# A change to a kernel

A Trainium2 kernel in raw Bass. Each change is traced through the code before it is run; then its result is given, and at the end why.

## The inputs

From the reference program:

~~~python
D_MODEL = 1024
BATCH = 1
SEQ = 512
DEPTH = 1
CONV_CH = D_MODEL // 2
CONV_WIDTH = 31
MLA_HEADS = 8
QK_NOPE = D_MODEL // 16
QK_ROPE = D_MODEL // 32
V_DIM = D_MODEL // 16
Q_LORA = 3 * D_MODEL // 8
KV_LORA = D_MODEL // 4
N_BRANCH = 2
IN_COLS = 2 * CONV_CH + Q_LORA + KV_LORA + QK_ROPE + N_BRANCH * D_MODEL
MEM_LEN = 256
X_HEADS = 4
X_HEAD_DIM = D_MODEL // 8
D_FF = 4 * D_MODEL
Q_BLOCK = 128
ROPE_THETA = 10000.0
EPS = 1e-6
CHUNK = 128
A_WIDTH = D_MODEL
A_GROUPS = 8
A_GROUP_DIM = A_WIDTH // A_GROUPS
N_HEADS = 16
HEAD_DIM = 64
B_WIDTH = N_HEADS * HEAD_DIM
DILATED_PATTERNS = ((128, 1), (512, 4), (2048, 16))
BLOCK = 128
N_BRANCHES = 2
NEG_INF = -1e30
IN_COLS_2 = 3 * A_WIDTH + 4 * B_WIDTH + N_BRANCHES * D_MODEL
_drawn_inputs = setup_inputs
def setup_inputs(seed=0):
    out = dict(first_inputs(seed))
    for name, value in second_inputs(seed + 1).items():
        if name != "x":
            out[name + "_2"] = value
    return out
def setup_inputs(seed=0):
    import zlib
    import numpy as np
    out = dict(_drawn_inputs(seed))
    spreads = {}
    factors = {'norm_mix_g': 6.6,
     'conv_b': 3.83,
     'conv_ln_g': 6.507,
     'conv_ln_b': 7.825,
     'q_norm_g': 8.0,
     'kv_norm_g': 8.0,
     'norm_xattn_g': 8.0,
     'norm_mem_g': 8.0,
     'norm_mlp_g': 8.065,
     'final_norm_g': 2.682,
     'b_s_2': 8.232,
     'g_v_2': 25.124}
    for name, (base, spread) in spreads.items():
        noise = np.random.default_rng([zlib.crc32(name.encode()), seed]).standard_normal(out[name].shape)
        drawn = base * np.exp(spread * noise) if base else spread * noise
        out[name] = __import__('jax').numpy.asarray(drawn.astype(out[name].dtype))
    for name, factor in factors.items():
        out[name] = (out[name] * factor).astype(out[name].dtype)
    return out
~~~

## The kernel

This version passes the check below. Parts that the changes do not touch are left out, as marked.

~~~python
from contextlib import ExitStack
import numpy as np
import concourse.bass as bass
from concourse import mybir
F32 = mybir.dt.float32
F32R = mybir.dt.float32r
I32 = mybir.dt.int32
ALU = mybir.AluOpType
ACT = mybir.ActivationFunctionType
AX_X = mybir.AxisListType.X
P = 128
S = 512
D = 1024
DT = D // P
QT = S // P
# ... lines 16 to 18 left out
TAPS = 31
PAD = TAPS - 1
HEADS = 8
NOPE, ROPE, VD = 64, 32, 64
# ... lines 23 to 25 left out
EPS = 1e-6
BIG = 1e30
PAIRS = 8
# ... lines 29 to 31 left out
CROSS_Q_SCALE = -float(XD ** -0.5)
DILATED_Q_SCALE = -0.125
VECS = [("norm_mix_g", 8), ("conv_b", 4), ("conv_ln_g", 4), ("conv_ln_b", 4), ("q_norm_g", 3), ("kv_norm_g", 2),
        ("norm_xattn_g", 8), ("norm_mem_g", 8), ("norm_mlp_g", 8), ("final_norm_g", 8), ("g_norm_2", 8),
        ("g_v_2", 8), ("g_final_2", 8)]
COL, NVEC = {}, 0
for _name, _n in VECS:
    COL[_name] = NVEC
# ... lines 40 to 54 stand in the diff
SQ0, SUMMED, _t, _s = {}, {}, 0, 0
for _name, _n in NORMS:
    SQ0[_name] = _t
    _t, _s = _t + _n, _s + (1 if _name in ADDED else _n)
    SUMMED[_name] = _s
ADD0, _t = {}, 0
for _name in ADDED:
    ADD0[_name], _t = _t, _t + dict(NORMS)[_name] - 1
SPLITS = [("mix", 8, 0), ("q", 3, 1), ("kv", 2, 1), ("xattn", 8, 0), ("mlp", 8, 0), ("raw", 8, 0),
# ... lines 64 to 78 left out
class Idx:
# ... lines 80 to 86 left out
    def v(self):
        return self.times(1)
# ... lines 89 to 91 left out
    def slot(self, m):
        assert self.per % m == 0
        return self.static % m
def build(nc, a, out):
    ctx = ExitStack()
    with ctx:
        def sem(name):
            return ctx.enter_context(nc.semaphore(name))
        def sb(name, shape, dt=F32, stack=ctx):
            return stack.enter_context(nc.sbuf_tensor(name, shape, dt))
        def bank(name):
            return ctx.enter_context(nc.psum_tensor(name, [P, 512], F32))
        lin = [bank("lin0"), bank("lin1")]
        sc = [bank("sc0"), bank("sc1"), bank("sc2")]
        tr = [bank("tr0"), bank("tr1")]
        ob = bank("ob")
        uh = sb("uh", [P, DT, S], F32R)
        ul = sb("ul", [P, DT, S], F32R)
# ... lines 110 to 141 left out
        vh = sb("vh", [P, DT, S], F32R, st)
        vl = sb("vl", [P, DT, S], F32R, st)
        av = sb("av", [P, PAIRS, S], stack=st)
# ... lines 145 to 148 left out
        wh = sb("wh", [P, 4, 1024], F32R)
        wl = sb("wl", [P, 4, 1024], F32R)
# ... lines 151 to 155 left out
        both = sb("both", [P, DT])
        taps = sb("taps", [P, CT * TAPS])
        consts = sb("consts", [P, NCONST])
        small = sb("small", [P, 80])
        logit = sb("logit", [P, 1280])
# ... lines 161 to 164 left out
        ta, tb, tc, td, te = (sb(n, [P, S]) for n in ("ta", "tb", "tc", "td", "te"))
        bias = sb("bias", [P, S])
# ... lines 167 to 171 left out
        std, rstd = small[:, 4:8], small[:, 8:12]
# ... lines 173 to 179 left out
        final_rstd, final_sq = small[:, 28:32], small[:, 60:64]
        st = ExitStack()
        acc = sb("acc", [P, CT, S], stack=st)
        otok = sb("otok", [P, QT, S], stack=st)
# ... lines 184 to 193 left out
        ya = sb("ya", [P, PAIRS, S])
        ybh, ybl = uh, ul
        otp = sb("otp", [P, QT, P])
        rbc = sb("rbc", [P, S])
        nlog = sb("nlog", [P, S])
        atok = sb("atok", [P, QT, P])
        cq = gates[:, 11:16, :]
        ws, bsb = ya[:, PAIRS - 1, 0:P], ya[:, PAIRS - 1, P:2 * P]
        mlp_scale = logit[:, 0:S]
# ... lines 203 to 208 stand in the diff
        sum_h, sum_x1, sum_gate, gate_sq = qt, kt, logit[:, S:2 * S], logit[:, 0:S]
        mem_landed, vecs_landed, taps_landed, consts_landed, pos_landed = (
            sem(n + "_landed") for n in ("mem", "vecs", "taps", "consts", "pos"))
        x_landed = [sem(f"x{q}_landed") for q in range(QT)]
        xsq_made, x_turned = sem("xsq_made"), sem("x_turned")
        x_std, x_rstd, xn_made = sem("x_std"), sem("x_rstd"), sem("xn_made")
        raw_landed = [sem("raw0_landed"), sem("raw1_landed")]
        swapped_landed, gating_landed = sem("swapped_landed"), sem("gating_landed")
        hi_made, lo_made = sem("hi_made"), sem("lo_made")
        chunk_entered = sem("chunk_entered")
# ... lines 219 to 226 left out
        std_made, rstd_made, diag_made, bc_ready = (sem(n) for n in ("std_made", "rstd_made", "diag_made", "bc_ready"))
# ... lines 228 to 239 left out
        m_made, m_high, m_low = sem("merged_made"), sem("merged_high"), sem("merged_low")
# ... lines 241 to 247 left out
        x1_made = sem("x1_made")
# ... lines 249 to 252 left out
        hsq_made, hsq_added, gsq_made, gsq_added = (sem(n) for n in ("hsq_made", "hsq_added", "gsq_made", "gsq_added"))
        xmin_made, mem_high, mem_low = sem("xmin_made"), sem("mem_high"), sem("mem_low")
        fin_scaled_vector, fin_scaled_scalar = sem("fin_scaled_vector"), sem("fin_scaled_scalar")
        sq_added, conv_added = sem("sq_added"), sem("conv_added")
        added_summed, gating_made = sem("added_summed"), sem("gating_made")
        gv_made, gvt_ready, atok_placed = sem("gv_made"), sem("gvt_ready"), sem("atok_placed")
        ws_masked, wst_ready, wst_placed = sem("ws_masked"), sem("wst_ready"), sem("wst_placed")
        mix_ready, mix_read, ya_made = sem("mix_ready"), sem("mix_read"), sem("ya_made")
# ... lines 261 to 267 stand in the diff
                eng.wait_ge(s, v)
        def now(eng, v):
            return v if isinstance(v, int) else eng.snap(eng.to_reg(v))
        def phase(name, per_c=0, per_j=0, i=None):
            return Idx(CHUNK0[name], per_c, i), Idx(JOB0[name], per_j, i)
        def col(name, k=0):
            return cols[:, COL[name] + k:COL[name] + k + 1]
        def evacuated(eng, j):
            eng.wait_ge(lin_freed[j.slot(2)], (j + 2).half())
# ... lines 277 to 283 left out
        BC_READ = {n: (u_made, NORMED0[n] + k) for n, k in (("q", 3), ("kv", 2))}
        BC_READ.update(conv=(y_norm, CT), mem=(mem_scaled, 1), mlp=(mlp_scaled, 1), second=(rbc_made, 1),
                       final=(x1_made, DT))
        NTOK = {"mem": MEM}
        WIDTH = {"q": QLORA, "kv": KVLORA, "conv": CONV}
        NTILES = dict(NORMS)
        SPLIT_TILES = {n: k for n, k, _ in SPLITS}
# ... lines 291 to 296 left out
        SCORES_AT = [1, 1, 2, 3]
# ... lines 298 to 300 left out
        def _(sp):
            def view(w):
                return w.rearrange("(k p) m -> p k m", p=P)
            def place(c, k, m):
                at = now(sp, (c + -1).v())
                if not isinstance(at, int):
                    sp.wait_ge(lo_made, 1)
                wait(sp, lo_made, at)
                return raw[:, c.slot(2), 0:k * m].rearrange("p (k m) -> p k m", k=k)
            def load(c, w, first, k, m):
                src = view(w)[:, :, bass.ds(now(sp, first), m)]
                sp.dma_start(place(c, k, m), src).then_inc(raw_landed[c.slot(2)], 16)
            def load_rope(c, w, first, rope, k):
                half = ROPE // 2
                src, second, front = (view(w)[:, :, bass.ds(now(sp, at), n)] for at, n in
                                      ((first, 96), (rope + half, half), (rope, half)))
                dst = place(c, k, P)
                sp.dma_start(dst[:, :, 0:96], src).then_inc(raw_landed[c.slot(2)], 16)
                sp.dma_start(dst[:, :, 96:96 + half], second).then_inc(swapped_landed, 16)
                sp.dma_start(dst[:, :, 96 + half:P], front).then_inc(swapped_landed, 16)
            def stream(name, w, first, k, m):
                with sp.Fori(0, COUNTS[name][0] // 4) as i:
                    c, _ = phase(name, 4, 0, i)
                    for n in range(4):
                        load(c + n, w, first + m * n + (m * 4) * i, k, m)
# ... lines 326 to 330 left out
            c, _ = phase("latent")
            for m in range(5):
                if m == 2:
                    sp.dma_start(crows[:], a["conv_w"][0]).then_inc(taps_landed, 16)
                    sp.dma_start(consts[:], a["shape_consts"]).then_inc(consts_landed, 16)
# ... lines 336 to 340 left out
            with sp.Fori(0, 2) as i:
                c, _ = phase("conv", 4, 0, i)
                for m in range(4):
                    load(c + m, w_in, (m % 2) * CONV + (m // 2) * P + (2 * P) * i, DT, P)
            with sp.Fori(0, HEADS) as i:
                c, _ = phase("heads", 4, 0, i)
# ... lines 347 to 352 left out
            c, _ = phase("w_out")
            for m in range(DT):
                if m == 2:
                    sp.wait_ge(m_made, DT)
                    sp.dma_start(memtok[:], a["mem"][0].rearrange("(q p) n -> p q n", p=P)).then_inc(mem_landed, 16)
                load(c + m, a["w_out"][0], P * m, DT, P)
            stream("xkv", a["w_xkv"][0], 0, DT, P)
            stream("xq", a["w_xq"][0], 0, DT, P)
            stream("xo", a["w_xo"][0], 0, 4, 256)
            for half in range(2):
                stream(f"up{half}", a["w_mlp1"][0], half * FF // 2, DT, P)
                with sp.Fori(0, 4) as i:
                    c, _ = phase(f"down{half}", 4, 0, i)
                    for m in range(4):
                        first = half * FF // 2 + (m % 2) * D
                        load(c + m, a["w_mlp2"][0][first:first + D, :], (m // 2) * P + (2 * P) * i, DT, P)
            stream("av", w_in2, D, DT, P)
            with sp.Fori(0, PAIRS) as i:
                c, _ = phase("pairs", 8, 0, i)
                for m, first in enumerate((3, 4, 5, 0, 2, 6, 7, 8)):
                    load(c + m, w_in2, first * D + P * i, DT, P)
                    if m == 3:
                        weights, biases = a["w_s_2"][0][i], a["b_s_2"][0][i].partition_broadcast(P)
                        sp.wait_ge(mix_read, i + 1)
                        sp.dma_start(ws, weights).then_inc(gating_landed, 16)
# ... lines 378 to 388 stand in the diff
            step(pool.memset(ident[:], 0.0))
            pool.affine_select(out=ident[:], in_=ident[:], compare_op=ALU.not_equal, fill=1.0, base=0,
                               pattern=[[-1, P]], channel_multiplier=1).then_inc(pool_made, 1)
            step(pool.memset(bias[:], 0.0))
            pool.affine_select(out=bias[:], in_=bias[:], compare_op=ALU.is_ge, fill=BIG, base=S - P,
                               pattern=[[-1, S]], channel_multiplier=1).then_inc(pool_made, 1)
            def add_squares(name):
                n = NTOK.get(name, S)
                for f in range(1, NTILES[name]):
                    s_ = SQ0[name] + f
                    pool.wait_ge(sq_made, s_ + 1)
                    wait(pool, sq_added, ADD0[name] + f - 1)
                    total = TOTAL.get(name, sq_total)[:, 0:n]
                    pool.tensor_tensor(total, total, SLOTS.get(name, (ta, tb))[s_ % 2][:, 0:n], ALU.add)\
                        .then_inc(sq_added, 1)
            add_squares("q")
            add_squares("kv")
            pool.wait_ge(tap_done, 2 * (TAPS + 1))
            pool.tensor_tensor(conv_total[:], acc[:, 0, :], acc[:, 1, :], ALU.add).then_inc(conv_added, 1)
            for t in range(2, CT):
                pool.wait_ge(tap_done, (t + 1) * (TAPS + 1))
                pool.wait_ge(conv_added, t - 1)
                pool.tensor_tensor(conv_total[:], conv_total[:], acc[:, t, :], ALU.add).then_inc(conv_added, 1)
# ... lines 412 to 418 left out
            add_squares("mlp")
            pool.wait_ge(table_made, 1)
            pool.affine_select(out=nlog[:], in_=nlog[:], compare_op=ALU.is_ge, fill=BIG, base=S - P,
                               pattern=[[-1, S]], channel_multiplier=1).then_inc(pool_made, 1)
            pool.wait_ge(std_made, NORM_NO["mlp"] + 1)
# ... lines 424 to 426 left out
            with pool.Fori(0, DT) as f:
                for n, (total, part) in enumerate(((sum_h, ta), (sum_x1, tb))):
                    pool.wait_ge(hsq_made, 2 * f + (n + 1))
                    pool.wait_ge(hsq_added, 2 * f + n + 1)
                    pool.tensor_tensor(total[:], total[:], part[:], ALU.add).then_inc(hsq_added, 1)
            pool.memset(sum_gate, 0.0).then_inc(sums_cleared, 1)
            pool.wait_ge(sums_cleared, 3)
            with pool.Fori(0, PAIRS) as f:
                pool.wait_ge(gsq_made, f + 1)
                pool.wait_ge(gsq_added, f + 1)
                pool.tensor_tensor(sum_gate, sum_gate, gate_sq, ALU.add).then_inc(gsq_added, 1)
            with pool.Fori(0, PAIRS) as i:
                at = now(pool, 32 * i + 32)
                pool.wait_ge(table_made, 1)
# ... lines 441 to 447 stand in the diff
                at = slice(k * w + m * P, k * w + (m + 1) * P)
                ins = pe.matmul(o, wh[:, slot, at], xh_, start=start, stop=False)
                if enter:
                    ins.then_inc(chunk_entered, 1)
                pe.matmul(o, wh[:, slot, at], xl_, start=False, stop=False)
                return pe.matmul(o, wl[:, slot, at], xh_, start=False, stop=stop)
            def open_job(j):
                wait(pe, lin_freed[j.slot(2)], j.half())
                return lin[j.slot(2)]
            def job(c, j, rows, xh_, xl_, n=S, before=None, between={}):
                o = open_job(j)[:, 0:n]
                wait(pe, lo_made, (c + 1).v())
                for k in range(rows):
                    if before is not None:
                        before(k)
                    if k in between:
                        between[k]()
                    ins = products(o, c.slot(4), k, 0, xh_[:, k, :], xl_[:, k, :], k == 0, k == rows - 1, P, k == 0)
                ins.then_inc(lin_ready, 1)
            def two_jobs(c, j, xh_, xl_, before=None):
                wait(pe, lo_made, (c + 1).v())
# ... lines 469 to 476 left out
            def tiles_of(sem_, base):
                return lambda k: pe.wait_ge(sem_, base + k + 1)
            def turn_tile(dst, src, n=QT, idt=ident):
                for q in range(n):
                    ins = pe.transpose(dst[:, q * P:(q + 1) * P], src(q), idt[:])
                return ins
            def sum_total(name):
                pe.wait_ge(std_made, NORM_NO[name])
                pe.wait_ge(sq_added, ADD0[name] + NTILES[name] - 1)
                for q in range(NTOK.get(name, S) // P):
                    ins = pe.matmul(tr[1][:, q:q + 1], TOTAL.get(name, sq_total)[:, q * P:(q + 1) * P], ones[:, 0:1],
                                    start=q == 0, stop=True, skip_group_check=True)
                ins.then_inc(sq_summed, 1)
            def broadcast(name):
                k = BC_NO[name]
                if k:
                    pe.wait_ge(*BC_READ[BROADCAST[k - 1]])
                pe.wait_ge(diag_made, k + 1)
                n = NTOK.get(name, S)
                pe.matmul(tr[0][:, 0:n], ones[:], te[:, 0:n], start=True, stop=True).then_inc(bc_ready, 1)
# ... lines 497 to 510 left out
            def scores_of_two(n0):
                wait(pe, logits_made, n0.times(4, 1))
                for q in range(QT):
                    for banks, rows, ready in ((FIRST, slice(0, 64), scores_ready),
# ... lines 515 to 518 left out
                        if q:
                            ins.then_inc(ready, 1)
# ... lines 521 to 557 left out
            pe.transpose(tr[0][:, 0:NVEC], vrows[0:NVEC, :], ident[0:NVEC, 0:NVEC]).then_inc(vec_ready, 1)
            pe.wait_ge(start_made, 1)
            def turn_normed(f):
                if f >= 3:
                    pe.wait_ge(u_low, f - 2)
                turn_tile(sc[f % 3], lambda q: xn[:, q, f * P:(f + 1) * P]).then_inc(xt_ready, 1)
            def turn_bare(f):
                pe.wait_ge(*((u_low, DT) if f < 3 else (xt_copied, f - 2)))
                turn_tile(sc[f % 3], lambda q: xtok[:, q, f * P:(f + 1) * P]).then_inc(x_turned, 1)
            for q in range(QT):
                pe.wait_ge(x_landed[q], 16)
            pe.wait_ge(xn_made, QT)
# ... lines 570 to 700 left out
            job(c, j, DT, xuh, xul, before=tiles_of(u_low, U0["xattn"]))
# ... lines 702 to 720 left out
                job(c + m, j + m, DT, uh, ul, before=tiles_of(u_low, U0["mlp"]) if m == 0 else None)
            sum_total("mlp")
            for half in range(2):
# ... lines 724 to 729 left out
                with pe.Fori(0, 4) as i:
                    c, j = phase(f"down{half}", 4, 2, i)
                    for m in range(2):
                        o = open_job(j + m)[:]
                        for b in range(2):
                            cc = c + (2 * m + b)
                            wait(pe, lo_made, (cc + 1).v())
# ... lines 737 to 755 left out
            def pair(c, j, g, n0, n1):
                job(c + 2, j + 2, DT, vh, vl)
                def score():
# ... lines 759 to 761 left out
                    pe.wait_ge(std_made, NORM_NO["gate_v"] + 1)
                    scores_of_two(n0)
                def turn_values():
                    evacuated(pe, j + 2)
                    pe.wait_ge(logits_made, n0.times(4, 3))
                    turn_tile(tr[0], lambda q: td[:, q * P:(q + 1) * P]).then_inc(vtr_ready, 1)
# ... lines 768 to 773 left out
                turn_tile(tr[1], lambda q: tc[:, q * P:(q + 1) * P]).then_inc(gvt_ready, 1)
# ... lines 775 to 779 left out
                def turn_out_and_mixing():
                    pe.wait_ge(ws_masked, g.times(1, 1))
                    pe.wait_ge(out_copied, n1.times(1, 2))
                    pe.transpose(ob[:, 0:P], ws, ident[:]).then_inc(wst_ready, 1)
                    turn_tile(tr[0], lambda q: otp[:, q, :]).then_inc(ob_ready, 1)
                def mix():
                    pe.wait_ge(wst_placed, g.times(1, 1))
                    for q in range(QT):
                        ins = pe.matmul(tr[1][:, q * P:(q + 1) * P], atok[:, q, :], wst[:], start=True, stop=True)
                    ins.then_inc(mix_ready, 1)
                job(c + 7, j + 7, DT, vh, vl, between={2: turn_out_and_mixing, 5: mix})
                pe.wait_ge(mix_read, g.times(1, 2))
                pe.wait_ge(yb_made, g.times(1, 1))
            c, j = phase("pairs")
            job(c, j, DT, vh, vl, before=tiles_of(u_low, U0["second"]))
            def sum_gating():
                pe.wait_ge(gsq_added, PAIRS + 1)
                sum_added(sum_gate)
            job(c + 1, j + 1, DT, vh, vl, between={6: sum_gating})
            with pe.Fori(0, PAIRS - 1) as i:
                c, j = phase("pairs", 8, 8, i)
                pair(c, j, Idx(0, 1, i), Idx(HEADS, 2, i), Idx(HEADS + 1, 2, i))
                job(c + 8, j + 8, DT, vh, vl)
                job(c + 9, j + 9, DT, vh, vl)
# ... lines 804 to 825 stand in the diff
                act.dma_start(xtok[:, q, :], a["x"][0][q * P:(q + 1) * P, :]).then_inc(x_landed[q], 16)
            def split(c):
                if c.i is None and c.static >= NCHUNKS:
                    return
                size = chunk_size(c.static)
                v = 16 * (c.static // 2 + 1)
                act.wait_ge(raw_landed[c.slot(2)], v if c.i is None else v + (8 * c.per) * c.i)
                if size == 3 * P or c.static == CHUNK0["latent"] + 5:
                    v = 32 if size != 3 * P else 64 + 8 * (c.static - CHUNK0["heads"])
                    act.wait_ge(swapped_landed, v if c.i is None else v + (8 * c.per) * c.i)
                wait(act, chunk_entered, (c + -2).v())
                act.activation(wh[:, c.slot(4), 0:size], raw[:, c.slot(2), 0:size], ACT.Copy).then_inc(hi_made, 1)
            def read(j):
                act.wait_ge(lin_ready, (j + 1).v())
                return lin[j.slot(2)]
            def to(j, dst, func, rows=slice(0, P), n=S, **kw):
                act.activation(dst, read(j)[rows, 0:n], func, **kw).then_inc(lin_freed[j.slot(2)], 1)
            def square(name, f, src):
                s, n = SQ0[name] + f, NTOK.get(name, S)
                dst = SLOTS.get(name, (ta, tb))[s % 2][:, 0:n]
                if f == 0:
                    dst = TOTAL.get(name, sq_total)[:, 0:n]
                elif f >= 3:
                    act.wait_ge(sq_added, ADD0[name] + f - 2)
                elif name == "kv":
                    act.wait_ge(sq_added, ADD0["kv"])
                act.activation(dst, src[:, 0:n], ACT.Square).then_inc(sq_made, 1)
            def norm_std(name):
                if NTILES[name]:
                    act.wait_ge(sq_summed, SUMMED[name])
                wait(act, rstd_made, NORM_NO[name])
                n = NTOK.get(name, S) // P
                act.activation(std[:, 0:n], tr[1][:, 0:n], ACT.Sqrt, bias=eps4 if name == "gate_v" else eps,
                               scale=1.0 / WIDTH.get(name, D)).then_inc(std_made, 1)
            def norm_high(name, dst):
                for f in range(SPLIT_TILES[name]):
                    u = U0[name] + f
                    act.wait_ge(u_made, NORMED0[name] + f + 1)
                    act.activation(dst[:, f, :], (tc, td)[u % 2][:], ACT.Copy).then_inc(u_high, 1)
            def gain_high(dst, src, gain):
                act.activation(dst, src, ACT.Identity, scale=gain).then_inc(u_high, 1)
# ... lines 867 to 872 left out
            def copy_turned(n, k):
                w = (384, 512)[k]
                wait(act, pt_ready, n.times(3, 1 + 2 * k))
                act.activation(pt[:, 0:w], tr[0][:, 0:w], ACT.Copy).then_inc(pt_act, 1)
            act.wait_ge(start_made, 2)
            act.activation(small[:, 2:3], eps, ACT.Sqrt)
            def x_deviation(q):
                act.wait_ge(xsq_made, q + 1)
                act.activation(std[:, q:q + 1], x_sq[:, q:q + 1], ACT.Sqrt, bias=eps, scale=1.0 / D)\
                    .then_inc(x_std if q < QT - 1 else std_made, 1)
            for q in range(QT):
                act.wait_ge(x_landed[q], 16)
                wait(act, xsq_made, q)
                act.activation(logit[:, 0:D], xtok[:, q, :], ACT.Square, accum_out=x_sq[:, q:q + 1]).then_inc(xsq_made, 1)
# ... lines 887 to 896 left out
            for m in range(6):
# ... lines 898 to 902 left out
                if m < 4:
                    for f in (2 * m, 2 * m + 1):
                        act.wait_ge(x_turned, f + 1)
                        act.activation(h[:, f, :], sc[f % 3][:], ACT.Copy).then_inc(xt_copied, 1)
# ... lines 907 to 940 left out
            for t in range(CT):
                act.wait_ge(ot_ready, t + 1)
                act.activation(oh[:, t, :], sc[1 + t % 2][:], ACT.Copy).then_inc(o_high, 1)
            c, _ = phase("mla_out")
# ... lines 945 to 950 left out
            for t in range(CT + 1):
                if t < CT:
# ... lines 953 to 955 left out
                    act.activation((ta, tb)[t % 2][:], y, ACT.Tanh, bias=hb[:, t:t + 1], scale=0.5).then_inc(y_tanh, 1)
# ... lines 957 to 961 left out
            c, _ = phase("conv_out")
# ... lines 963 to 990 left out
            def x_exps(hd):
                for q in range(QT):
# ... lines 993 to 995 left out
                    act.activation(xp[:, hd % 2, q, :], b[:, (q % 2) * MEM:(q % 2 + 1) * MEM], ACT.Exp,
                                   bias=xnmax[:, k:k + 1], scale=minus_rstd[:, q:q + 1], accum_out=xden[:, k:k + 1]).then_inc(xp_made, 1)
# ... lines 998 to 1001 left out
            def x_high(hd):
                act.wait_ge(xo_ready, hd + 1)
                act.activation(xoh[:, hd, :], sc[2 * (hd % 2)][:], ACT.Copy).then_inc(xo_high, 1)
# ... lines 1005 to 1028 left out
            def up(half, trip):
                c, j = phase(f"up{half}", 4, 4, trip)
                f = Idx(16 * half, 4, trip)
                for m in range(4):
# ... lines 1033 to 1035 left out
                    act.activation(fh[:, 4 * trip + m, :], (tc, td)[m % 2][:], ACT.Copy).then_inc(f_high, 1)
            up(0, 0)
            norm_std("mlp")
            for half in range(2):
                with act.Fori(1 - half, 4) as i:
                    up(half, i)
                with act.Fori(0, 4) as i:
                    c, _ = phase(f"down{half}", 4, 2, i)
                    for m in range(2):
                        split(c + (2 * m + 2))
                        split(c + (2 * m + 3))
                        if half == 1:
# ... lines 1048 to 1052 left out
                            src = h[:, f.v(), :]
                            act.activation(uh[:, f.v(), :], src, ACT.Identity, scale=both[:, bass.ds(f.v(), 1)])\
                                .then_inc(u_high, 1)
                            act.activation(ta[:], src, ACT.Square).then_inc(hsq_made, 1)
                            act.activation(tb[:], src, ACT.Square, scale=cols[:, bass.ds(COL["final_norm_g"] + f.v(), 1)])\
                                .then_inc(hsq_made, 1)
            def gelu(j, k):
                act.activation(ta[:], read(j)[:], ACT.Square).then_inc(g_square, 1)
                act.wait_ge(g_poly, k)
                act.activation(ta[:], tb[:], ACT.Tanh, scale=GELU_C * GELU_A).then_inc(g_tanh, 1)
# ... lines 1063 to 1066 left out
            act.wait_ge(rstd_made, NORM_NO["second"] + 1)
            act.activation(std[:], final_sq[:], ACT.Sqrt, bias=eps).then_inc(std_made, 1)
            def gating_square(m):
                act.wait_ge(gating_made, m + 1)
                wait(act, gsq_added, m + 1)
                act.activation(gate_sq, av[:, m, :], ACT.Square).then_inc(gsq_made, 1)
            for m in range(PAIRS):
# ... lines 1074 to 1078 left out
                act.activation(ta[:], scaled, ACT.Square).then_inc(g_square, 1)
                for k, f in enumerate(NORMED_IN[m] or (None,)):
                    if f is not None:
                        act.wait_ge(u_made, NORMED0["second"] + f + 1)
                        act.activation(vh[:, f, :], (tc, td)[(U0["second"] + f) % 2][:], ACT.Copy).then_inc(u_high, 1)
                    if k == 0:
                        act.wait_ge(g_poly, m + 1)
                        act.activation(ta[:], tb[:], ACT.Tanh, scale=GELU_C * GELU_A).then_inc(g_tanh, 1)
# ... lines 1087 to 1090 left out
            with act.Fori(0, PAIRS) as i:
# ... lines 1092 to 1105 left out
                act.activation(ta[:], read(j + 4)[:], ACT.Tanh, scale=0.5).then_inc(silu_tanh, 1)
                exps(n1)
                split(c + 7)
                evacuated(act, j + 4)
                act.activation(ta[:], read(j + 5)[:], ACT.Tanh, scale=0.5).then_inc(silu_tanh, 1)
# ... lines 1111 to 1114 left out
                to(j + 6, av[:, g.v(), :], ACT.Tanh, scale=0.5)
                act.wait_ge(wst_ready, g.times(1, 1))
                act.activation(wst[:], ob[:, 0:P], ACT.Copy).then_inc(wst_placed, 1)
                act.wait_ge(yb_made, g.times(1, 1))
                act.activation(ybh[:, g.v(), :], tc[:], ACT.Copy).then_inc(yb_high, 1)
                split(c + 9)
                to(j + 7, gb[:, g.v(), :], ACT.Tanh, scale=0.5)
                split(c + 10)
            act.wait_ge(lin_ready, JOB0["proj_b"])
            c, _ = phase("proj_b")
            for m in range(DT):
                if m:
                    split(c + (m + 2))
# ... lines 1128 to 1155 stand in the diff
            def lower(c):
                if c.i is None and c.static >= NCHUNKS:
                    return
                size = chunk_size(c.static)
                dve.wait_ge(hi_made, (c + 1).v())
                dve.tensor_tensor(wl[:, c.slot(4), 0:size], raw[:, c.slot(2), 0:size],
                                  wh[:, c.slot(4), 0:size].bitcast(F32), ALU.subtract).then_inc(lo_made, 1)
            def read(j):
                dve.wait_ge(lin_ready, (j + 1).v())
                return lin[j.slot(2)]
            def freed(ins, j):
                ins.then_inc(lin_freed[j.slot(2)], 1)
# ... lines 1168 to 1170 left out
            def norm_rstd(name, dst=rstd):
                k, n = NORM_NO[name], NTOK.get(name, S) // P
                dve.wait_ge(std_made, k + 1)
                dve.reciprocal(dst[:, 0:n], std[:, 0:n]).then_inc(rstd_made, 1)
                dve.wait_ge(rstd_made, k + 1)
            def diagonal(name, r_, squared=False):
                for q in range(NTOK.get(name, S) // P):
                    at = r_[:, q:q + 1]
# ... lines 1179 to 1196 left out
            def gain_low(dst, src, gain, high, k):
                dve.wait_ge(u_high, k)
                dve.scalar_tensor_tensor(dst, src, gain, high.bitcast(F32), ALU.mult, ALU.subtract).then_inc(u_low, 1)
            def maxima(n, ready=scores_ready, banks=SECOND, scored=None):
                for q in range(QT):
                    at = now(dve, (n if scored is None else scored).times(3, SCORES_AT[q]))
                    dve.wait_ge(pool_made, 2)
                    wait(dve, ready, at)
# ... lines 1205 to 1208 left out
            def middle(n):
                wait(dve, probs_made, n.times(4, 4))
                wait(dve, out_copied, n.times(1, 1))
                dve.reciprocal(rden, den).then_inc(rden_made, 1)
                wait(dve, pt_ready, n.times(3, 2))
                dve.tensor_copy(pt[:, 512:896], tr[1][:, 0:384]).then_inc(pt_dve, 1)
            def outputs(n, dst):
                wait(dve, rden_made, n.times(1, 1))
                wait(dve, out_ready, n.times(1, 1))
                dve.tensor_tensor(dst, ob[:, 0:QT * VD].rearrange("p (q d) -> p q d", q=QT),
                                  rden.unsqueeze(2).broadcast_to([P, QT, VD]), ALU.mult).then_inc(out_copied, 1)
            for k, s_ in enumerate((logits_made, pt_act, pt_dve, out_copied, mix_read, yb_low, ya_made, gsq_added,
                                    hsq_added)):
                dve.memset(small[:, 64 + k:65 + k], 0.0).then_inc(s_, 1)
            dve.memset(ones[:], 1.0).then_inc(start_made, 1)
            dve.memset(small[:, 0:1], EPS)
            dve.memset(small[:, 1:2], 4 * EPS).then_inc(start_made, 1)
# ... lines 1226 to 1233 left out
            def x_normed(q):
                if q < QT - 1:
                    dve.wait_ge(x_std, q + 1)
                    dve.reciprocal(rstd[:, q:q + 1], std[:, q:q + 1]).then_inc(x_rstd, 1)
                    dve.wait_ge(x_rstd, q + 1)
                else:
                    dve.wait_ge(std_made, 1)
                    dve.reciprocal(rstd[:, q:q + 1], std[:, q:q + 1]).then_inc(rstd_made, 1)
                    dve.wait_ge(rstd_made, 1)
                dve.wait_ge(x_landed[q], 16)
                dve.tensor_scalar(xn[:, q, :], xtok[:, q, :], rstd[:, q:q + 1], None, ALU.mult).then_inc(xn_made, 1)
# ... lines 1245 to 1247 left out
            dve.tensor_copy(cols[:], tr[0][:, 0:NVEC]).then_inc(vec_copied, 1)
# ... lines 1249 to 1259 left out
            def rope_arguments():
# ... lines 1261 to 1274 left out
                dve.scalar_tensor_tensor(ang, ang, c_a, tmp, ALU.mult, ALU.add).then_inc(trig_arg, 1)
# ... lines 1276 to 1312 left out
            def head(c, j, n, run):
# ... lines 1314 to 1325 left out
                at = n.times(VD)
                outputs(n, otok[:, :, at:at + VD] if n.i is None else otok[:, :, bass.ds(at, VD)])
                lower(c + 6)
            def two_heads(c, j, t, n):
                def tap(w):
                    zt, at = z[:, t, w % TAPS:w % TAPS + S], (acc[:, t, :], te[:])[w % 2]
# ... lines 1332 to 1398 left out
            def add_to_h(f, j, scale=None):
                at = h[:, f, :]
                if scale is None:
                    freed(dve.tensor_tensor(at, read(j)[:], at, ALU.add), j)
                else:
                    freed(dve.scalar_tensor_tensor(at, read(j)[:], scale, at, ALU.mult, ALU.add), j)
# ... lines 1405 to 1468 left out
            c, _ = phase("xq")
# ... lines 1470 to 1508 left out
            for half in range(2):
# ... lines 1510 to 1515 left out
                with dve.Fori(0, 4) as i:
                    c, j = phase(f"down{half}", 4, 2, i)
                    for m in range(2):
# ... lines 1519 to 1523 left out
                        at = h[:, f.v(), :]
# ... lines 1525 to 1530 left out
                if half == 0:
# ... lines 1532 to 1545 left out
                    dve.tensor_tensor(nlog[:], rbc[:], bias[:], ALU.add).then_inc(table_made, 1)
# ... lines 1547 to 1552 left out
            dve.tensor_tensor(final_sq, final_sq, final_rstd, ALU.mult).then_inc(rstd_made, 1)
# ... lines 1554 to 1557 left out
            dve.tensor_copy(rbc[:], tr[0][:]).then_inc(rbc_made, 1)
            dve.wait_ge(rbc_made, 1)
            def gelu(j, k, dst):
                dve.wait_ge(g_square, k)
                dve.scalar_tensor_tensor(tb[:], ta[:], 1.0 / GELU_A, read(j)[:], ALU.add, ALU.mult).then_inc(g_poly, 1)
# ... lines 1563 to 1573 left out
            for m in range(PAIRS):
# ... lines 1575 to 1581 left out
                dve.scalar_tensor_tensor(tb[:], ta[:], 1.0 / GELU_A, scaled, ALU.add, ALU.mult).then_inc(g_poly, 1)
# ... lines 1583 to 1585 left out
                dve.scalar_tensor_tensor(av[:, m, :], ta[:], 1.0, scaled, ALU.add, ALU.mult).then_inc(gating_made, 1)
# ... lines 1587 to 1598 left out
            with dve.Fori(0, PAIRS) as i:
# ... lines 1600 to 1604 left out
                dve.wait_ge(yb_low, g.times(1, 1))
# ... lines 1606 to 1611 left out
                dve.tensor_copy(vtok[:].rearrange("p q d -> p (q d)"), tr[0][:]).then_inc(vtok_placed, 1)
# ... lines 1613 to 1622 left out
                dve.scalar_tensor_tensor(tb[:], tb[:], 0.25, te[:], ALU.mult, ALU.mult).then_inc(gate_prod, 1)
                dve.wait_ge(gvt_ready, g.times(1, 1))
                dve.tensor_tensor(atok[:], tr[1][:].rearrange("p (q d) -> p q d", q=QT),
                                  rstd.unsqueeze(2).broadcast_to([P, QT, P]), ALU.mult).then_inc(atok_placed, 1)
# ... lines 1627 to 1635 left out
                dve.scalar_tensor_tensor(tc[:], tr[0][:], 0.5, te[:], ALU.mult, ALU.mult).then_inc(yb_made, 1)
                dve.wait_ge(mix_ready, g.times(1, 1))
                dve.tensor_tensor(ta[:].rearrange("p (q t) -> p q t", q=QT), tr[1][:].rearrange("p (q t) -> p q t", q=QT),
                                  bsb.unsqueeze(1).broadcast_to([P, QT, P]), ALU.add).then_inc(mix_read, 1)
                dve.wait_ge(mix_read, g.times(1, 2))
                dve.wait_ge(gate_prod, g.times(1, 1))
                dve.tensor_tensor(ya[:, i, :], ta[:], tb[:], ALU.mult).then_inc(ya_made, 1)
                low(ybl[:, i, :], tc[:], ybh[:, i, :], yb_high, g.times(1, 1), yb_low)
                lower(c + 9)
                lower(c + 10)
            dve.wait_ge(yb_made, PAIRS)
            diagonal("final", final_rstd)
            c, j = phase("proj_b")
            for m in range(DT):
                if m:
                    lower(c + (m + 2))
                at = gb[:, m, :]
                freed(dve.scalar_tensor_tensor(at, at, 1.0, read(j + m)[:], ALU.add, ALU.mult), j + m)
                low(vl[:, m, :], ya[:, m, :], vh[:, m, :], ya_high, m + 1, ya_low)
                dve.wait_ge(bc_ready, BC_NO["final"] + 1)
                dve.scalar_tensor_tensor(h[:, m, :], h[:, m, :], col("final_norm_g", m), tr[0][:], ALU.mult,
                                         ALU.mult).then_inc(x1_made, 1)
            evacuated(dve, j + (DT - 1))
            c, j = phase("proj_a")
            for m in range(DT):
# ... lines 1661 to 1678 stand in the diff
        "w_proj_a_2", "w_proj_b_2", "w_out_2", "g_final_2"]
def shape_consts():
    c = np.zeros((P, NCONST), np.float32)
    half = ROPE // 2
    freq = np.float32(10000.0) ** (-np.arange(half, dtype=np.float32) / np.float32(half))
    c[64:, 0] = np.tile(freq, 4)
    c[64:96, 2], c[64:96, 3] = -1.0, np.float32(np.pi / 2)
# ... lines 1686 to 1688 left out
def kernel(**inputs):
# ... lines 1690 to 1697 left out
    out = nc.dram_tensor("out_0_dram", (1, S, D), F32, kind="ExternalOutput").ap()
# ... lines 1699 to 1701 left out
~~~

## The check

Each version is built for the chip and then run in the instruction-level simulator with its race detector on. The run must end, and the outputs must be finite and agree with the reference within bounds. A version can fail by a data race, a semaphore race, a deadlock, NaN or inf, wrong values, a read of memory that it has not written, or a refusal by the build. The simulator fills memory that was never written with NaN and refuses most reads of bytes that still belong to an earlier tile. The race detector takes semaphore waits and drains, with what follows from them, as order. Queue order serves between TensorE's matmuls and transposes, except in the row-tile case below; on another engine it does not order a compute instruction's write after an earlier compute instruction's read, whatever the distance. It also counts as data races, when nothing orders them, two engines on one PSUM bank and 32-partition quadrant, reads included; two matmuls from different row tiles of one tiling mode into one bank and quadrant; and two Pool instructions in which different Q7 cores both read or both write the same 16 partitions, the cores being counted from each operand's start partition. A wait on an engine's compute instruction covers its earlier compute instructions. Most reads of SBUF or PSUM bytes last written under another tensor's name are refused, padding included.

## Change 1, to the kernel above

~~~diff
--- before.py
+++ after.py
@@ -40,15 +40,15 @@
     NVEC += _n
 PHASES = [("latent", 6, 6), ("conv", 8, 8), ("heads", 32, 32), ("mla_out", 4, 8), ("conv_out", 4, 8),
           ("w_out", 8, 8), ("xkv", 8, 8), ("xq", 4, 4), ("xo", 4, 8), ("up0", 16, 16), ("down0", 16, 8), ("up1", 16, 16),
-          ("down1", 16, 8), ("av", 8, 8), ("pairs", 64, 64), ("proj_b", 8, 8), ("proj_a", 8, 8), ("w_out2", 8, 8)]
+          ("down1", 16, 8), ("av", 8, 8), ("pairs", 64, 64), ("proj_b", 8, 8), ("proj_a", 8, 8), ("w_out2", 8, 0)]
 CHUNK0, JOB0, NCHUNKS, NJOBS = {}, {}, 0, 0
 for _name, _c, _j in PHASES:
     CHUNK0[_name], JOB0[_name] = NCHUNKS, NJOBS
     NCHUNKS += _c
     NJOBS += _j
 NORMS = [("mix", 0), ("q", 3), ("kv", 2), ("conv", 4), ("mem", 8), ("xattn", 8), ("mlp", 8), ("second", 0),
-         ("final", 0), ("gate_v", 0), ("out", 8)]
-ADDED = ["q", "kv", "conv", "mem", "xattn", "mlp", "out"]
+         ("final", 0), ("gate_v", 0)]
+ADDED = ["q", "kv", "conv", "mem", "xattn", "mlp"]
 NORM_NO = {n: k for k, (n, _) in enumerate(NORMS)}
 BROADCAST = ["q", "kv", "conv", "mem", "mlp", "second", "final"]
 BC_NO = {n: k for k, n in enumerate(BROADCAST)}
@@ -203,6 +203,7 @@
         mem_scale = td[:, 0:MEM]
         fin = ya[:].rearrange("p f s -> p (f s)").rearrange("p (q n) -> p q n", q=QT)
         scaled = pt[:, 0:S]
+        out_gain, row_sq = logit[:, 0:D], small[:, 40:48]
         sq_total = logit[:, 0:S]
         TOTAL = {"q": pt[:, 0:S], "kv": vtok[:].rearrange("p q d -> p (q d)")}
         conv_total = ta
@@ -261,7 +262,10 @@
         silu_tanh, gate_prod = sem("silu_tanh"), sem("gate_prod")
         ob_ready, yb_made, yb_high, yb_low = (sem(n) for n in ("ob_ready", "yb_made", "yb_high", "yb_low"))
         ya_high, ya_low = sem("ya_high"), sem("ya_low")
-        fin_made, fin_ready, fin_copied, stored = (sem(n) for n in ("fin_made", "fin_ready", "fin_copied", "stored"))
+        fin_ready, fin_copied, stored = (sem(n) for n in ("fin_ready", "fin_copied", "stored"))
+        gain_landed, rows_ready, rows_added, row_squared, row_base, row_gained, row_std, row_rstd = (
+            sem(n) for n in ("gain_landed", "rows_ready", "rows_added", "row_squared", "row_base", "row_gained",
+                             "row_std", "row_rstd"))
         vector_steps, pool_steps = sem("vector_steps"), sem("pool_steps")
         def wait(eng, s, v):
             if not isinstance(v, int) or v > 0:
@@ -378,11 +382,19 @@
                         sp.dma_start(bsb, biases).then_inc(gating_landed, 16)
             stream("proj_b", a["w_proj_b_2"][0], 0, DT, P)
             stream("proj_a", a["w_proj_a_2"][0], 0, DT, P)
-            stream("w_out2", a["w_out_2"][0], 0, DT, P)
-            for q in (0, 2, 1, 3):
-                sp.wait_ge((fin_scaled_vector, fin_scaled_scalar)[q // 2], q % 2 + 1)
-                sp.dma_start(out[0][q * P:(q + 1) * P, :], fin[:, q, :]).then_inc(stored, 16)
-            sp.wait_ge(stored, 16 * QT)
+            sp.wait_ge(yb_made, PAIRS)
+            sp.dma_start(out_gain, a["g_final_2"].partition_broadcast(P)).then_inc(gain_landed, 16)
+            c, _ = phase("w_out2")
+            for m in range(8):
+                n, k = 512 * (m // 4), 2 * (m % 4)
+                src = view(a["w_out_2"][0])[:, k:k + 2, n:n + 512]
+                sp.dma_start(place(c + m, 2, 512), src).then_inc(raw_landed[(c + m).slot(2)], 16)
+            for q in range(QT):
+                for n in range(2):
+                    sp.wait_ge((fin_scaled_scalar, fin_scaled_vector)[n], q + 1)
+                    sp.dma_start(out[0][q * P:(q + 1) * P, 512 * n:512 * n + 512], fin[:, q, 512 * n:512 * n + 512])\
+                        .then_inc(stored, 16)
+            sp.wait_ge(stored, 16 * 2 * QT)
         @block.gpsimd
         def _(pool):
             step = chain(pool, pool_steps)
@@ -441,7 +453,6 @@
                 pool.wait_ge(gating_landed, at)
                 pool.affine_select(out=ws, in_=ws, compare_op=ALU.is_ge, fill=0.0, base=0, pattern=[[-1, P]],
                                    channel_multiplier=1).then_inc(ws_masked, 1)
-            add_squares("out")
         @block.tensor
         def _(pe):
             def products(o, slot, k, m, xh_, xl_, start, stop, w, enter):
@@ -804,22 +815,40 @@
             c, j = phase("pairs")
             g = PAIRS - 1
             pair(c + 8 * g, j + 8 * g, Idx(g), Idx(HEADS + 2 * g), Idx(HEADS + 1 + 2 * g))
-            def turn_output(f):
-                pe.wait_ge(fin_made, f + 1)
-                if f >= 3:
-                    pe.wait_ge(fin_copied, f - 2)
-                turn_tile(sc[f % 3], lambda q: (tc, td)[f % 2][:, q * P:(q + 1) * P]).then_inc(fin_ready, 1)
-            for name, hi, lo, ready, base in (("proj_b", ybh, ybl, yb_low, 1), ("proj_a", vh, vl, ya_low, 0),
-                                              ("w_out2", uh, ul, m_low, DT)):
-                c, j = phase(name)
-                for m in range(DT):
-                    job(c + m, j + m, DT, hi, lo, before=tiles_of(ready, base) if m == 0 else None)
-                    if name == "proj_b" and m == 0:
-                        broadcast("final")
-                    if name == "w_out2" and m:
-                        turn_output(m - 1)
-            turn_output(DT - 1)
-            sum_total("out")
+            def turn_residual(f):
+                pe.wait_ge(x1_made, f + 1)
+                if f >= 2:
+                    pe.wait_ge(fin_copied, f - 1)
+                turn_tile(tr[f % 2], lambda q: h[:, f, q * P:(q + 1) * P]).then_inc(fin_ready, 1)
+            c, j = phase("proj_b")
+            for m in range(DT):
+                job(c + m, j + m, DT, ybh, ybl, before=tiles_of(yb_low, 1) if m == 0 else None)
+                if m == 0:
+                    broadcast("final")
+            c, j = phase("proj_a")
+            for m in range(DT):
+                job(c + m, j + m, DT, vh, vl, before=tiles_of(ya_low, 0) if m == 0 else None)
+                turn_residual(m)
+            evacuated(pe, j + (DT - 2))
+            evacuated(pe, j + (DT - 1))
+            pe.wait_ge(fin_copied, DT)
+            c, _ = phase("w_out2")
+            for m in range(8):
+                banks = ((sc[0], sc[1], sc[2], ob), (lin[0], lin[1], tr[0], tr[1]))[m // 4]
+                slot = (c + m).slot(4)
+                wait(pe, lo_made, (c + m + 1).v())
+                for q in range(QT):
+                    for k in range(2):
+                        f, at, tok = 2 * (m % 4) + k, slice(512 * k, 512 * k + 512), slice(q * P, (q + 1) * P)
+                        if q == 0:
+                            wait(pe, m_low, DT + f + 1 if m < 4 else 0)
+                        ins = pe.matmul(banks[q][:], uh[:, f, tok], wh[:, slot, at], start=f == 0, stop=False)
+                        if q == 0 and k == 0:
+                            ins.then_inc(chunk_entered, 1)
+                        pe.matmul(banks[q][:], ul[:, f, tok], wh[:, slot, at], start=False, stop=False)
+                        ins = pe.matmul(banks[q][:], uh[:, f, tok], wl[:, slot, at], start=False, stop=f == DT - 1)
+                    if m % 4 == 3:
+                        ins.then_inc(rows_ready, 1)
         @block.scalar
         def _(act):
             for q in range(QT):
@@ -1128,28 +1157,35 @@
                 act.wait_ge(ya_made, m + 2)
                 act.activation(vh[:, m, :], ya[:, m, :], ACT.Copy).then_inc(ya_high, 1)
             c, _ = phase("proj_a")
+            act.wait_ge(ya_low, DT)
             for m in range(DT):
                 split(c + (m + 2))
                 act.wait_ge(m_made, DT + m + 1)
                 act.activation(uh[:, m, :], (tc, td)[m % 2][:], ACT.Copy).then_inc(m_high, 1)
-            def fin_copy(f):
-                act.wait_ge(fin_ready, f + 1)
-                act.activation(fin[:, :, f * P:(f + 1) * P], sc[f % 3][:].rearrange("p (q n) -> p q n", q=QT), ACT.Copy)\
+                act.wait_ge(fin_ready, m + 1)
+                act.activation(fin[:, :, m * P:(m + 1) * P], tr[m % 2][:].rearrange("p (q n) -> p q n", q=QT), ACT.Copy)\
                     .then_inc(fin_copied, 1)
             act.activation(small[:, 2:3], eps, ACT.Sqrt)
-            c, j = phase("w_out2")
-            for m in range(DT):
+            def row_squares(n, q):
+                act.wait_ge(rows_added, 4 * n + q + 1)
+                act.activation((ta, tb)[q % 2][:], fin[:, q, 512 * n:512 * n + 512], ACT.Square,
+                               accum_out=row_sq[:, 4 * n + q:4 * n + q + 1]).then_inc(row_squared, 1)
+            c, _ = phase("w_out2")
+            for m in range(8):
                 split(c + (m + 2))
-                evacuated(act, j + m)
-                square("out", m, h[:, m, :])
-                if m:
-                    fin_copy(m - 1)
-            norm_std("out")
-            fin_copy(DT - 1)
-            act.wait_ge(fin_copied, DT)
-            act.wait_ge(rstd_made, NORM_NO["out"] + 1)
-            for q in (2, 3):
-                act.activation(fin[:, q, :], fin[:, q, :], ACT.Copy, scale=rstd[:, q:q + 1]).then_inc(fin_scaled_scalar, 1)
+                if m == 4:
+                    for q in range(QT):
+                        row_squares(0, q)
+            act.wait_ge(row_base, 1)
+            for q in range(QT):
+                row_squares(1, q)
+                act.wait_ge(row_squared, QT + q + 1)
+                act.activation(std[:, q:q + 1], row_sq[:, QT + q:QT + q + 1], ACT.Sqrt, bias=row_sq[:, q:q + 1],
+                               scale=1.0 / D).then_inc(row_std, 1)
+                act.wait_ge(row_gained, q + 1)
+                act.wait_ge(row_rstd, q + 1)
+                act.activation(fin[:, q, 0:512], fin[:, q, 0:512], ACT.Copy, scale=rstd[:, q:q + 1])\
+                    .then_inc(fin_scaled_scalar, 1)
         @block.vector
         def _(dve):
             step = chain(dve, vector_steps)
@@ -1661,18 +1697,34 @@
                 lower(c + (m + 2))
                 merge(m, j + m, av, gb, DT)
             merge_low(DT - 1, DT)
-            c, j = phase("w_out2")
-            dve.wait_ge(x1_made, DT)
-            for m in range(DT):
+            c, _ = phase("w_out2")
+            def add_rows(n, q):
+                bank = ((sc[0], sc[1], sc[2], ob), (lin[0], lin[1], tr[0], tr[1]))[n][q]
+                at = fin[:, q, 512 * n:512 * n + 512]
+                dve.wait_ge(fin_copied, DT)
+                dve.wait_ge(rows_ready, 4 * n + q + 1)
+                dve.scalar_tensor_tensor(at, bank[:], 0.5, at, ALU.mult, ALU.add).then_inc(rows_added, 1)
+            for m in range(8):
                 lower(c + (m + 2))
-                add_to_h(m, j + m, 0.5)
-                evacuated(dve, j + m)
-                wait(dve, fin_ready, m - 1)
-                dve.tensor_scalar((tc, td)[m % 2][:], h[:, m, :], col("g_final_2", m), None, ALU.mult).then_inc(fin_made, 1)
-            norm_rstd("out")
-            dve.wait_ge(fin_copied, DT)
-            for q in range(2):
-                dve.tensor_scalar(fin[:, q, :], fin[:, q, :], rstd[:, q:q + 1], None, ALU.mult).then_inc(fin_scaled_vector, 1)
+                if m == 3:
+                    for q in range(QT):
+                        add_rows(0, q)
+                if m == 5:
+                    dve.wait_ge(row_squared, QT)
+                    dve.tensor_scalar(row_sq[:, 0:QT], row_sq[:, 0:QT], 1.0 / D, EPS, ALU.mult, ALU.add)\
+                        .then_inc(row_base, 1)
+                    dve.wait_ge(gain_landed, 16)
+                    for q in range(QT):
+                        at = fin[:, q, 0:512]
+                        dve.tensor_tensor(at, at, out_gain[:, 0:512], ALU.mult).then_inc(row_gained, 1)
+            for q in range(QT):
+                add_rows(1, q)
+                dve.wait_ge(row_std, q + 1)
+                dve.reciprocal(rstd[:, q:q + 1], std[:, q:q + 1]).then_inc(row_rstd, 1)
+                dve.wait_ge(row_rstd, q + 1)
+                at = fin[:, q, 512:1024]
+                dve.scalar_tensor_tensor(at, at, rstd[:, q:q + 1], out_gain[:, 512:1024], ALU.mult, ALU.mult)\
+                    .then_inc(fin_scaled_vector, 1)
 USED = ["x", "mem", "positions", "norm_mix_g", "w_in", "conv_w", "conv_b", "conv_ln_g", "conv_ln_b", "w_conv_out",
         "q_norm_g", "w_uq", "kv_norm_g", "w_ukv", "w_mla_out", "w_out", "norm_xattn_g", "norm_mem_g", "w_xq", "w_xkv",
         "w_xo", "norm_mlp_g", "w_mlp1", "w_mlp2", "final_norm_g", "g_norm_2", "w_in_2", "w_s_2", "b_s_2", "g_v_2",
~~~

### Trace

1. Hunks in order.
 - PHASES: `w_out2` keeps 8 chunks and drops to 0 jobs. NORMS and ADDED lose "out".
 - New aliases: `out_gain = logit[:, 0:D]`, `row_sq = small[:, 40:48]`.
 - Semaphores: `fin_made` goes, and eight row/gain semaphores come.
 - SP: `yb_made` wait, gain DMA, eight chunk loads of [128, 2, 512], eight half-row stores.
 - Pool: `add_squares("out")` is removed.
 - PE: `turn_residual` into tr0/tr1 during proj_a, then w_out2 token-major into eight banks.
 - ACT: `act.wait_ge(ya_low, DT)`, fin copies from tr, row squares, std, scaling of the lower halves.
 - DVE: `add_rows`, base, gain, reciprocal, upper halves.

2. Chunk sizes. Each load fills `raw[:, slot, 0:1024]`, since k*m = 2*512. `split` and `lower` use `chunk_size(c.static)`, whose body is left out. The old w_out2 chunk was DT*P = 1024, so the size is unchanged. `wh` is [P, 4, 1024], and PE slices `slice(512*k, 512*k+512)` for k = 0, 1: in range. Chunk m covers k-tiles 2*(m%4) and +1 and columns 512*(m//4). `f = 2*(m%4)+k` agrees.

3. chunk_entered. `split(c+m+2)` waits on chunk_entered for `c-2` of its own chunk. PE increments once per chunk, at q == 0 and k == 0, with the first matmul of the chunk. Does an increment at the start of chunk c permit overwriting the slot of chunk c-1? Split of chunk X waits for value X-2, so chunk X-3 has been entered and chunk X-4 is finished; X writes slot X%4, the slot of X-4. The PE completes in order, so this holds. `lower` writes wl after hi_made of X, so it is covered through ACT's wait. `place` waits lo_made ≥ c-1, which frees raw slot c-2. Sound.

4. SP order. `sp.wait_ge(yb_made, PAIRS)` stands before the w_out2 loads and after stream proj_a. Those streams need lo_made of earlier chunks only, so SP can reach the wait, and yb_made = 8 comes from the last pair. No cycle.

5. `out_gain` overwrites logit[:, 0:1024]. Latest users: `gate_sq` = logit 0:S, `sum_gate` = logit S:2S, and the softmax logits. Gating squares and the sum end before gate_v's norm. Pair logits are read by ACT exps and PE's transposes. The DVE write `yb_made` follows `outputs` and `ob_ready`, which descend from exps through probabilities, transposes and PE. A wait on yb_made covers earlier DVE instructions, and the chain to ACT runs through probs_made. PE's `sum_added(sum_gate)` precedes gate_v std. The last reader is closed by yb_made = 8.
   The source `a["g_final_2"].partition_broadcast(P)`: COL counts 8 tiles for it, so it is D long; its declared rank is in a left-out line. `b_s_2` is used as `a["b_s_2"][0][i]`, and other names carry a leading [0]. `a["mem"][0]`, `a["conv_w"][0]` and `a["w_out_2"][0]` all carry a batch/depth axis; for `g_final_2`, as for `final_norm_g`, the VECS load is hidden. Were it [1, 1024], a broadcast would give [128, 1, 1024], a matter of shape only; the printed lines do not decide it.

6. `row_sq = small[:, 40:48]`. Printed users of small: 0:3, 4:12, 28:32, 60:64 and 64:73. Lines 167 to 179 are partly left out, so other names could sit at 40:48. They would be attention statistics (`den`, `rden`, maxima) or x_sq. At this point all pairs are over, and ACT's first write follows rows_added, a late DVE increment. DVE reads and earlier ACT writes of such columns are therefore behind. If the columns lie in the same tensor `small`, no name conflict arises.

7. `fin` is a view of `ya`. ACT now writes `fin[:, :, m*P:(m+1)*P]` during proj_a, trip m. The flat index is q*1024 + m*128, which spans ya tiles 2q and 2q+1. Readers of ya: ACT's vh copies, earlier on the same engine, and DVE's `low(vl[:, m, :], ya[:, m, :], ..., ya_low)`. `act.wait_ge(ya_low, DT)` is the guard. The memset list does `small[:, 64+k]` increments for `yb_low, ya_made`; `ya_low` is not in that list, so it starts at 0, agreeing with `tiles_of(ya_low, 0)`. Value 8 means all eight lows are done. ACT's own vh reads before its fin writes: "on another engine queue order does not order a write after an earlier read". DVE's low waits ya_high m+1, so ya_low = 8 carries those reads. `ws` and `bsb` lie in ya[:, 7]; their readers, PE and DVE, ended before ya_made for pair 7. Closed.

8. Can ya_low reach 8 before ACT arrives? DVE's proj_b loop does `lower(c+m+2)`, which needs ACT splits up to proj_b's last trip. At m = 7 `lower(c+9)` is proj_a chunk 1. In ACT's proj_b loop `if m: split(c+(m+2))` covers m = 7, so split(c+9) comes before the ya_low wait. The DVE product at m = 7 reads job j+7, which needs lo_made of c+7: available. vh copies for m up to 7: the visible trip has `act.wait_ge(ya_made, m+2)` and a vh write, where ya_made starts at 1, so 9 is reached. No cycle.

9. `turn_residual(f)` after proj_a job f: `x1_made ≥ f+1` comes from DVE's proj_b loop, all done before proj_a. Final h is `h * final_norm_g * tr[0]`, read from tr[0]; DVE's last read of tr[0] is x1_made = 8, but turn_residual(0) waits only x1_made ≥ 1 before writing tr[0]. Does anything else order it? PE's proj_a job 0 first waits `tiles_of(ya_low, 0)`, for ya_low ≥ 1..8 across k = 0..7. In DVE's loop, low for m = 7 precedes the x1 product for m = 7, so ya_low = 8 covers x1_made through 7 only.

10. The m = 7 product still needs an order: it is DVE's last proj_b instruction before `evacuated(dve, j+7)`. PE's job 0 of proj_a also does open_job: `wait(lin_freed[j.slot(2)], j.half())`. For proj_a job J (even), half counts the even-slot jobs before it, ending with proj_b job 6, freed at m = 6. That is earlier than the m = 7 product. Chunk waits: lo_made ≥ c+1 for proj_a chunk 0, lowered at m = 6. So PE's job 0 of proj_a can be issued with the x1 product of m = 7 still outstanding.

11. Is there a hidden order from job 0's length? Job 0 itself takes 24 matmuls after ya_low = 8 at k = 7. The product on DVE starts just after low(7), with `bc_ready` already met. PE's remaining k = 7 work is three matmuls, then the transposes into tr[0]. x1_made ≥ 1 has long been met, and `if f >= 2` excludes f = 0 from fin_copied. PE's write to tr[0] therefore races the DVE read of tr[0] at m = 7, on one bank and all quadrants.

12. Could `tr[0]`'s other protection count, such as fin_copied or m_made? The first turn waits nothing else, and `identity` reads are harmless. The removed code turned output into sc banks, never tr. Between these two engines the race detector takes only semaphore waits and drains, with what follows from them, as order, and none of these orders product 7 before turn_residual(0). The value would also be at risk: h[:, 7] could be multiplied by transposed data instead of the broadcast.
   One more path: the PE transposes read h[:, 0], made at x1_made = 1, so the read is right and only the bank is exposed.

13. Remaining places. `turn_residual(1)` writes tr[1]; its last DVE use is the mix read, covered by `mix_read` in pair. `fin_copied ≥ f-1` for f ≥ 2 frees the two tr banks. ACT trip m needs m_made DT+m+1, then fin_ready m+1; PE gives fin_ready m+1 after job m: no cycle. w_out2's first group uses sc and ob, last read by DVE/ACT in pairs, behind yb_made and wst_placed. Lin and tr for the second group follow two `evacuated` waits and fin_copied 8.
   m_low wait: DT+f+1 at q == 0, and the later q repeats are covered.
   `add_rows(0)` at m == 3 follows lower(c+5), which needs split(c+5) on ACT at trip 3, entering chunk 3: fine. ACT's row_squares at m == 4 come after split(c+6), which waits for chunk entries only. DVE's m == 5 wait for row_squared 4 is met by then.
   Scaling lower halves waits row_gained and row_rstd; std bias from row_sq waits row_base. Stores wait each scaled half. The scale 0.5, 1/D and EPS agree with the old form.

14. Weighing. Operands are legal and the arithmetic holds. The exposed access is the first `turn_tile(tr[f % 2], ...)` under `pe.wait_ge(x1_made, f + 1)` at f = 0, against DVE's m = 7 read of `tr[0][:]`. The x1_made threshold is 1 where 8 reads of that bank exist, and the nearest chain, ya_low = 8, ends one instruction short. The forecast is a data race on PSUM bank tr0. A hidden shape of `g_final_2` or a hidden user of small 40:48 is a lesser possibility.

Verdict before the run: it fails with a data race (chance of passing: 14 in 100).

### Result

The version failed with a data race.

~~~text
PsumBankConflict: PSUM bank conflict (core 0): PE WRITE(tr0) and the earlier DVE READ(tr0) both use PSUM bank 5, partitions 0-31, and nothing orders them: the earlier instruction is DVE instruction #1178 and engine PE is only synchronized with DVE instructions through #1177.
Prior Instruction I-8619 : DVE TensorScalarPtr wait:S[bc_ready]>=7 out=[dt.float32@h_set+3584:[[4096, 128], [1, 512]]] in=[dt.float32@h_set+3584:[[4096, 128], [1, 512]], dt.float32@cols_set+56:[[81, 128], [1, 1]], dt.float32@tr0_set:[[512, 128], [1, 512]]] op0=AluOpType.mult reverse0=False op1=AluOpType.mult reverse1=False apply_transpose=False is_tensor_scalar_addr=False is_scalar_tensor_tensor=True is_tensor_tensor_scan=False negate_second_output=False  update:S[x1_made]++1
Current Instruction I-4619 :  PE Matmult wait:S[x1_made]>=1 out=[dt.float32@tr0_set:[[512, 128], [1, 128]]] in=[dt.float32@ident_set:[[128, 128], [1, 128]], dt.float32@h_set:[[4096, 128], [1, 128]]] start_tensor_calc=True stop_tensor_calc=True is_transpose=True tile_size=(128, 128) tile_position=(0, 0) 
~~~

## Trying a fix

Steps 9 to 12 found this. I-8619, DVE #1178, is the m = 7 product reading tr0; I-4619 is the first residual transpose, waiting for x1_made >= 1. PE knows DVE only through #1177. The eighth x1_made increment must precede the first turn.

~~~diff
--- before.py
+++ after.py
@@ -817,5 +817,5 @@
             pair(c + 8 * g, j + 8 * g, Idx(g), Idx(HEADS + 2 * g), Idx(HEADS + 1 + 2 * g))
             def turn_residual(f):
-                pe.wait_ge(x1_made, f + 1)
+                pe.wait_ge(x1_made, DT)
                 if f >= 2:
                     pe.wait_ge(fin_copied, f - 1)
@@ -1169,4 +1169,5 @@
             def row_squares(n, q):
                 act.wait_ge(rows_added, 4 * n + q + 1)
+                wait(act, row_squared, 4 * n + q - 1)
                 act.activation((ta, tb)[q % 2][:], fin[:, q, 512 * n:512 * n + 512], ACT.Square,
                                accum_out=row_sq[:, 4 * n + q:4 * n + q + 1]).then_inc(row_squared, 1)
~~~

The eighth x1_made closes every broadcast read of tr0 before the first turn, and DVE reaches it without needing that turn. As a precaution, row_squares now also waits before reusing ta or tb two squares later; those counts come from earlier ACT instructions, so no cycle arises. The w_out2 tail has not yet been shown clean: a left-out user of small columns 40 to 48 or a bank reader could surface, but its printed waits hold. Chance of passing: 82 in 100.

The patched version passed the check.

The run confirms the order on `tr[0]`; the patched version was not run on a chip. `pe.wait_ge(x1_made, DT)` cures the fault, giving up only a first turn that could start before the m = 7 product is done. Later turns inherit that wait on PE, so their repeats add no order. The `row_squared` hunk orders reuse of `ta` and `tb` on ACT; no run tested it alone, so its need is not proven.

## Why change 1 failed

A wait for a bank's new source data does not by itself protect its old contents. The rule that two engines' accesses to one PSUM bank and quadrant need an order stands in the check's text and in the Trainium skill's PSUM page. That page measures a TensorE write meeting a VectorE read as an error with mostly wrong data, so an overlap on the chip could give wrong data. Before the change, outputs were turned into `sc[f % 3]`, and `tr[0]` was not rewritten after the "final" broadcast.

The trace in hindsight. Steps 9 and 10 decided it: the `ya_low` chain stops at `low` for m = 7, one DVE instruction short. `lin_freed` reaches only proj_b job 6 and `lo_made` only m = 6, so neither helps; both recounts hold.

Step 11 is false in "Job 0 itself takes 24 matmuls after ya_low = 8 at k = 7": 24 is the whole job (8 × 3), and only 3 follow that wait, as the same step later says. In step 9, "all done before proj_a" holds only in DVE's own program order; as step 10 shows, PE's proj_a job 0 can run while the m = 7 product is outstanding. In step 13, `split(c+5)` needs chunk 2 entered by step 3's count, not chunk 3, and `split(c+6)` waits for `raw_landed` as well as for chunk entries. Step 7 leaves Pool out of the readers of `ws`: its `affine_select` reads it too, and `ws_masked` orders that read through PE and the mix before `ya_made`.

Steps 2, 5 and 6 rested partly on left-out lines. The doubts over the shape of `g_final_2` and over `small[:, 40:48]` are settled as far as the check goes, since the patched version keeps both lines and passes. No second fault was reported. The trace did not examine `(ta, tb)[q % 2]` in `row_squares`: for n = 0 the writes at q = 2 and q = 3 reuse `ta` from q = 0 and `tb` from q = 1, and in the failing version no wait on `row_squared` stands between them. The patched version adds one, but no message shows whether the check would have refused the reuse.

To carry over. When a PSUM bank gets a new writer, check that its wait covers the last read of the bank's old contents, as well as the readiness of the data being moved in; a per-tile count such as `f + 1` can satisfy the second and miss the first.
